# A change to a kernel

A Trainium2 kernel in raw Bass. Each change is traced through the code before it is run; then its result is given, and at the end why.

## The inputs

From the reference program:

~~~python
D_MODEL = 1024
BATCH = 1
SEQ = 512
DEPTH = 2
CHUNK = 64
HEAD_DIM = 64
ATTN_HEADS = 8
ATTN_KV_HEADS = 2
ATTN_GROUP = ATTN_HEADS // ATTN_KV_HEADS
WINDOW = 128
WINDOW_CHUNKS = WINDOW // CHUNK
HGRN_HEADS = 8
HGRN_K = 64
HGRN_V = 64
ATTN_WIDTH = ATTN_HEADS * HEAD_DIM
ATTN_KV_WIDTH = ATTN_KV_HEADS * HEAD_DIM
HGRN_KW = HGRN_HEADS * HGRN_K
HGRN_WIDTH = HGRN_HEADS * HGRN_V
MIX_WIDTH = ATTN_WIDTH + HGRN_WIDTH
IN_COLS = ATTN_WIDTH + 2 * ATTN_KV_WIDTH + 2 * HGRN_KW + 2 * HGRN_WIDTH
D_FF = 2816
REL_BUCKETS = 32
REL_MAX_DIST = 128
NORM_EPS = 1e-6
NEG_INF = -1e30
kernel_name = 'hymba_swa_sink_hgrn2_macaron_sandwich'
_drawn_inputs = setup_inputs
def setup_inputs(seed: int = 0) -> dict:
    key = jax.random.key(seed)
    ks = jax.random.split(key, 12)
    f32 = jnp.float32
    x = jax.random.normal(ks[0], (BATCH, SEQ, D_MODEL), f32)
    norm_gains = 1.0 + 0.05 * jax.random.normal(ks[1], (DEPTH, 6, D_MODEL), f32)
    w_ffn_in = jax.random.normal(ks[2], (DEPTH, 2, D_MODEL, 2 * D_FF), f32) * D_MODEL ** -0.5
    w_ffn_out = jax.random.normal(ks[3], (DEPTH, 2, D_FF, D_MODEL), f32) * D_FF ** -0.5
    w_in = jax.random.normal(ks[4], (DEPTH, D_MODEL, IN_COLS), f32) * D_MODEL ** -0.5
    w_out = jax.random.normal(ks[5], (DEPTH, MIX_WIDTH, D_MODEL), f32) * MIX_WIDTH ** -0.5
    attn_sinks = 0.5 * jax.random.normal(ks[6], (DEPTH, ATTN_HEADS), f32)
    attn_out_gain = 1.0 + 0.05 * jax.random.normal(ks[7], (DEPTH, ATTN_WIDTH), f32)
    rel_bias = 0.5 * jax.random.normal(ks[8], (REL_BUCKETS, ATTN_HEADS), f32)
    hgrn_lb_logits = 0.5 * jax.random.normal(ks[9], (DEPTH, HGRN_KW), f32)
    hgrn_norm_gain = 1.0 + 0.05 * jax.random.normal(ks[10], (DEPTH, HGRN_WIDTH), f32)
    return {'x': x, 'norm_gains': norm_gains, 'w_ffn_in': w_ffn_in, 'w_ffn_out': w_ffn_out,
            'w_in': w_in, 'w_out': w_out, 'attn_sinks': attn_sinks, 'attn_out_gain': attn_out_gain,
            'rel_bias': rel_bias, 'hgrn_lb_logits': hgrn_lb_logits, 'hgrn_norm_gain': hgrn_norm_gain}
def setup_inputs(seed=0):
    import zlib
    import numpy as np
    out = dict(_drawn_inputs(seed))
    spreads = {}
    factors = {'attn_sinks': 8.0}
    for name, (base, spread) in spreads.items():
        noise = np.random.default_rng([zlib.crc32(name.encode()), seed]).standard_normal(out[name].shape)
        drawn = base * np.exp(spread * noise) if base else spread * noise
        out[name] = __import__('jax').numpy.asarray(drawn.astype(out[name].dtype))
    for name, factor in factors.items():
        out[name] = (out[name] * factor).astype(out[name].dtype)
    return out
~~~

## The kernel

This version passes the check below. Parts that the changes do not touch are left out, as marked.

~~~python
from contextlib import ExitStack
import numpy as np
import concourse.bass as bass
from concourse import mybir
from concourse.alu_op_type import AluOpType as ALU
ACT = mybir.ActivationFunctionType
F32 = mybir.dt.float32
F32R = mybir.dt.float32r
U32 = mybir.dt.uint32
AX_X = mybir.AxisListType.X
P = 128
DEPTH, SEQ, D_MODEL, D_FF = 2, 512, 1024, 2816
HEADS, HEAD_DIM, CHUNK = 8, 64, 64
WINDOW = 2 * CHUNK
KT = D_MODEL // P
FT = D_FF // P
NT = HEADS // 2
# ... lines 18 to 21 left out
HCHUNKS = SEQ // P
# ... lines 23 to 26 left out
F, QA, Q, I = range(4)
SCORE_SETS = NLEV // 2 + 1
RELS = WINDOW + CHUNK - 1
RAW_SLOTS, SPLIT_SLOTS, PROJ_BANKS, SQ_SLOTS = 4, 2, 4, 2
TILES = 8
CW = TILES * P
DOWN_CHUNKS = -(-FT // TILES)
FFN_IN, FFN_OUT = 2 * FT, KT * DOWN_CHUNKS
KV_CHUNKS = 4
C_UP0 = 0
C_DOWN0 = C_UP0 + FFN_IN
C_KV = C_DOWN0 + FFN_OUT
C_GROUP0 = C_KV + KV_CHUNKS
C_GROUPS = C_GROUP0 + 4
C_OUT = C_GROUPS + 4 * NT
C_UP1 = C_OUT + KT
C_DOWN1 = C_UP1 + FFN_IN
LAYER_CHUNKS = C_DOWN1 + FFN_OUT
# ... lines 45 to 47 left out
J_KV = J_DOWN0 + KT
J_GROUP0 = J_KV + 2
J_GROUPS = J_GROUP0 + 4
J_OUT = J_GROUPS + 4 * NT
J_UP1 = J_OUT + KT
J_DOWN1 = J_UP1 + FFN_IN
LAYER_JOBS = J_DOWN1 + KT
Q_PRE = [0, 16, 36]
Q_YA = 24
Q_POST = [8, 28, 44]
LAYER_SQ = 52
P_GAIN, P_YA, P_YH, P_SINK, P_LB = 0, 6 * KT, 6 * KT + NT, 6 * KT + 2 * NT, 6 * KT + 3 * NT
P_COLS = P_LB + NT
# ... lines 61 to 77 left out
def build_program(nc, xT, stream, params, sinks, rel_bias, one_hot, masks, out):
    with ExitStack() as ctx:
        def sb(name, shape, dt=F32, scope=ctx):
            return scope.enter_context(nc.sbuf_tensor(name, shape, dt))
        def sem(name):
            return ctx.enter_context(nc.semaphore(name))
        X = sb("X", [P, KT, SEQ])
        HHI = sb("HHI", [P, KT, SEQ], F32R)
        HLO = sb("HLO", [P, KT, SEQ], F32R)
# ... lines 87 to 89 left out
        Y = sb("Y", [P, KT, SEQ])
        R = sb("R", [P, SEQ])
        RP = sb("RP", [P, SEQ])
        SS = sb("SS", [P, SEQ])
        SQ = sb("SQ", [P, SQ_SLOTS, SEQ])
        TMP = sb("TMP", [P, SEQ])
        UB = sb("UB", [P, SEQ])
        ones = sb("ones", [P, P])
        block_ones = sb("block_ones", [P, P])
        ident = sb("ident", [P, P])
        par = sb("par", [P, DEPTH, P_COLS])
        cur = sb("cur", [P, P_COLS])
# ... lines 102 to 110 left out
        with ExitStack() as ffn_scope:
            UHI = sb("UHI", [P, FT, SEQ], F32R, ffn_scope)
            ULO = sb("ULO", [P, FT, SEQ], F32R, ffn_scope)
        kT = sb("kT", [P, CHUNK + SEQ])
        vT = sb("vT", [P, CHUNK + SEQ])
# ... lines 116 to 119 left out
        S = sb("S", [P, 8 * WINDOW + 8])
        PT = sb("PT", [P, 8, P])
        PROJ = sb("PROJ", [P, 4, SEQ])
        GATE = sb("GATE", [P, 4, SEQ])
        BC = sb("BC", [P, SEQ])
        KK = sb("KK", [P, SEQ])
        DD = sb("DD", [P, 4, SEQ])
# ... lines 127 to 131 left out
        G = sb("G", [P, NT, SEQ])
# ... lines 133 to 135 left out
        bank = [ctx.enter_context(nc.psum_tensor(f"bank{n}", [P, SEQ], F32)) for n in range(8)]
        rel_scratch = nc.dram_tensor("rel_scratch", (CHUNK * HEADS * RELS,), F32, kind="Internal").ap()
        relT = KZ[0:CHUNK, 0:3, :].rearrange("p a b -> p (a b)")[:, 0:HEADS * RELS]
        oh_sb = QC[0:BUCKETS, 0, :, :].rearrange("p a b -> p (a b)")[:, 0:RELS]
        rel_sb = small[0:BUCKETS, 0, :]
        oh_rel = Y[0:BUCKETS, 0:3, :].rearrange("p a b -> p (a b)")[:, 0:HEADS * RELS]
        w_dma = [sem(f"w_dma{n}") for n in range(RAW_SLOTS)]
        w_hi = sem("w_hi")
        w_split = sem("w_split")
        w_used = sem("w_used")
# ... lines 146 to 152 stand in the diff
        setup_act = sem("setup_act")
        setup_pe = sem("setup_pe")
        setup_dma = sem("setup_dma")
        cur_ready = sem("cur_ready")
        x_ready = sem("x_ready")
        h_hi = sem("h_hi")
# ... lines 159 to 170 stand in the diff
        logit_ready = sem("logit_ready")
        exp_ready = sem("exp_ready")
        p_ready = sem("p_ready")
        pt_full = sem("pt_full")
        pt_ready = sem("pt_ready")
        pv_full = sem("pv_full")
        ya_ready = sem("ya_ready")
# ... lines 178 to 195 left out
        g_sig = sem("g_sig")
        ya_sum = sem("ya_sum")
        ya_r = sem("ya_r")
        yh_sq = sem("yh_sq")
        yh_sum = sem("yh_sum")
        yh_r = sem("yh_r")
        z_ready = sem("z_ready")
        z_hi = sem("z_hi")
        z_lo = sem("z_lo")
# ... lines 205 to 208 left out
        def _(sp):
            sp.dma_start(par[:], params).then_inc(const_dma, 16)
            for half in range(2):
                dst = par[half * 64:half * 64 + 64, :, P_SINK:P_SINK + NT]
                src = sinks[:, half * NT:half * NT + NT].unsqueeze(0).to_broadcast([64, DEPTH, NT])
                sp.wait_ge(const_dma, 16 * (1 + half))
                sp.dma_start(dst, src).then_inc(const_dma, 16)
# ... lines 216 to 218 left out
            sp.dma_start(X[:], xT).then_inc(const_dma, 16)
# ... lines 220 to 222 left out
            sp.dma_start(rel_scratch.rearrange("(q c) -> q c", q=CHUNK), relT).then_inc(setup_dma, 16)
            sp.wait_ge(setup_dma, 16)
            for half in range(2):
                base = half * NT * RELS + CHUNK - 1
                src = bass.AP(tensor=rel_scratch.tensor, offset=base,
                              ap=[[HEADS * RELS - 1, CHUNK], [RELS, NT], [1, WINDOW]])
                sp.dma_start(bias[half * 64:half * 64 + 64, :, :], src).then_inc(setup_dma, 16)
# ... lines 230 to 233 left out
            for k in range(KT):
                sp.wait_ge(x_ready, 8 * (3 * DEPTH) + k + 1)
                sp.dma_start(out[:, k, :], X[:, k, :]).then_inc(stored, 16)
            sp.wait_ge(stored, 16 * KT)
        @block.gpsimd
        def _(pool):
# ... lines 240 to 243 left out
            pool.drain()
            for h in range(2):
                pool.memset(block_ones[64 * h:64 * h + 64, 64 * h:64 * h + 64], 1.0)
                pool.drain()
            pool.affine_select(out=ident[:], in_=ident[:], compare_op=ALU.not_equal, fill=1.0, base=0,
                               pattern=[[-1, P]], channel_multiplier=1)
            pool.drain()
            pool.memset(small[:, 2, 0:1], 0.0).then_inc(w_split, RAW_SLOTS)
            pool.memset(small[:, 2, 1:2], 0.0).then_inc(w_used, SPLIT_SLOTS)
            pool.memset(small[:, 2, 2:3], 0.0).then_inc(proj_free, PROJ_BANKS)
            pool.memset(small[:, 2, 3:4], 0.0).then_inc(sq_free, SQ_SLOTS)
            pool.memset(small[:, 2, 4:5], 0.0).then_inc(const_ready, 1)
            def split_lo(L, c, i=0, per=0):
                n = c % RAW_SLOTS
                pool.wait_ge(w_hi, L * LAYER_CHUNKS + i * per + (c + 1))
                pool.tensor_tensor(WLO[:, n % 2, :], RAW[:, n, :], WHI[:, n % 2, :], ALU.subtract).then_inc(w_split, 1)
# ... lines 260 to 296 left out
        def _(act):
            def split_hi(L, c, i=0, per=0):
                n = c % RAW_SLOTS
                assert per % RAW_SLOTS == 0
                act.wait_ge(w_dma[n], (L * (LAYER_CHUNKS // RAW_SLOTS) + i * (per // RAW_SLOTS) + (c // RAW_SLOTS + 1)) * 16)
                act.wait_ge(w_used, L * LAYER_CHUNKS + i * per + (c + 1))
                act.activation(WHI[:, n % 2, :], RAW[:, n, :], ACT.Copy).then_inc(w_hi, 1)
            def square(L, q, src):
                act.wait_ge(sq_free, L * LAYER_SQ + (q + 1))
                act.activation(SQ[:, q % 2, :], src, ACT.Square).then_inc(sq_done, 1)
            def rsqrt_mean(dst, src, count):
# ... lines 308 to 364 stand in the diff
                    act.wait_ge(vwin_full, L * 2 + (half + 1))
                    act.activation(vwin[:, 4 * half:4 * half + 4, :].rearrange("p a b -> p (a b)"), bank[6 + half][:],
                                   ACT.Copy).then_inc(vwin_ready, 1)
                with act.Fori(0, NT) as t:
                    it = L * NT + t
                    def ahead(n):
                        split_hi(L, C_GROUPS + n + 2, t, 4)
                    def decays(n):
                        dst = DD[:, n % DD_SLOTS, :]
# ... lines 374 to 390 left out
                    act.wait_ge(proj_free, L * LAYER_JOBS + t * 4 + (J_GROUP0 + 3 + PROJ_BANKS))
                    act.activation(SIGF, PROJ[:, F, :], ACT.Sigmoid)
                    act.activation(SIGNF, PROJ[:, F, :], ACT.Sigmoid, scale=-1.0)
                    act.activation(SIGQ, PROJ[:, Q, :], ACT.Sigmoid).then_inc(sig_ready, 1)
# ... lines 395 to 405 left out
                    for half in range(2):
                        act.wait_ge(pt_full, it * 2 + (half + 1))
                        act.activation(PT[:, 4 * half:4 * half + 4, :].rearrange("p a b -> p (a b)"),
                                       bank[6 + half][:], ACT.Copy).then_inc(pt_ready, 1)
                    act.wait_ge(vtok_full, it + 1)
                    act.activation(VTOK[:].rearrange("p a b -> p (a b)"), bank[5][:], ACT.Copy).then_inc(vtok_ready, 1)
# ... lines 412 to 414 left out
                    act.wait_ge(sq_free, L * LAYER_SQ + t + (Q_YA + 2))
                    act.activation(SQ[:, 0, :], bank[4][:], ACT.Square).then_inc(sq_done, 1)
                    act.activation(Y[:, bass.ds(t, 1), :].rearrange("p a n -> p (a n)"), bank[4][:], ACT.Copy)\
                        .then_inc(ya_ready, 1)
                    act.wait_ge(kht_full, it + 1)
                    act.activation(KHT[:].rearrange("p a b -> p (a b)"), bank[6][:], ACT.Copy).then_inc(kht_ready, 1)
                    for n in range(4, STAGES):
                        decays(n)
                    ahead(2)
                    act.wait_ge(o_full, it + 1)
# ... lines 425 to 446 stand in the diff
            with act.Fori(0, DEPTH) as L:
                split_hi(L, 0)
                split_hi(L, 1)
                ffn(L, 0)
                mixer(L)
                ffn(L, 2)
        @block.tensor
        def _(pe):
            def chunk(L, c, tiles, hi, lo, b, i=0, per=0, h_sem=None, h_value=None,
                      ready=True, done=True):
                slot = c % 2
                assert per % 2 == 0
                if ready:
                    pe.wait_ge(w_split, L * LAYER_CHUNKS + i * per + (c + 1 + RAW_SLOTS))
                for at, k, first, last in tiles:
                    if h_sem is not None:
                        pe.wait_ge(h_sem, h_value + (k + 1))
                    w = slice(at * P, at * P + P)
                    pe.matmul(bank[b][:], WHI[:, slot, w], hi[:, k, :], start=first, stop=False)
                    pe.matmul(bank[b][:], WHI[:, slot, w], lo[:, k, :], start=False, stop=False)
                    ins = pe.matmul(bank[b][:], WLO[:, slot, w], hi[:, k, :], start=False, stop=last)
                if done:
                    ins.then_inc(w_used, 1)
# ... lines 470 to 521 stand in the diff
                        ins.then_inc(vwin_full, 1)
                with pe.Fori(0, NT) as t:
                    it = L * NT + t
                    def next_group(n, k0=0, k1=KT):
                        if k0 == 0:
                            bank_free(L, J_GROUPS + n, t, 4)
                        chunk(L, C_GROUPS + n, FULL[k0:k1], HHI, HLO, n, t, 4, ready=k0 == 0, done=k1 == KT)
                    def scores(l):
# ... lines 530 to 538 left out
                        for c in range(HCHUNKS):
                            for h in range(2):
                                rows = slice(64 * h, 64 * h + 64)
                                if l < NLEV:
                                    at = (l % 2) * 256 + c * 64
# ... lines 544 to 551 left out
                    pe.wait_ge(proj_free, L * LAYER_JOBS + t * 4 + (J_GROUP0 + 2 + PROJ_BANKS))
                    pe.sem_inc(held)
                    for n in range(8):
                        for h in range(2):
                            rows = slice(64 * h, 64 * h + 64)
# ... lines 557 to 575 left out
                    for n in range(8):
                        for h in range(2):
                            rows = slice(64 * h, 64 * h + 64)
# ... lines 579 to 588 left out
                    for c in range(HCHUNKS - 1):
                        for h in range(2):
                            rows = slice(64 * h, 64 * h + 64)
# ... lines 592 to 609 left out
                    for h in range(2):
                        rows = slice(64 * h, 64 * h + 64)
                        for c in range(HCHUNKS):
                            dst = bank[6][rows, c * P:c * P + P]
                            ins = pe.matmul(dst, VTOK[:, c, rows], SM[:, h, c, :], start=True, stop=(c == 0))
                            if c > 0:
                                ins = pe.matmul(dst, ST[rows, c - 1, :], QB[rows, c * P:c * P + P],
                                                start=False, stop=True)
# ... lines 618 to 628 stand in the diff
                w = slice(2 * n * RELS, 2 * (n + 1) * RELS)
                ins = pe.matmul(bank[n][0:CHUNK, 0:2 * RELS], ones[0:BUCKETS, 0:CHUNK], oh_rel[:, w], start=True, stop=True)
            ins.then_inc(setup_pe, 1)
            with pe.Fori(0, DEPTH) as L:
                ffn(L, 0)
                mixer(L)
                ffn(L, 2)
        @block.vector
        def _(dve):
            def take(L, c, dst, src, i=0, per=0, jobs_r=True):
                dve.wait_ge(w_used, L * LAYER_CHUNKS + i * per + (c + 1 + SPLIT_SLOTS))
                if jobs_r:
                    return dve.tensor_tensor(dst, src, R[:], ALU.mult)
                return dve.tensor_copy(dst, src)
            def add_square(L, q, acc, slot=None):
# ... lines 644 to 700 stand in the diff
                    lower, upper = lb[:, bass.ds(t, 1)], lb[:, bass.ds(t + NT, 1)]
                    for n in range(4):
                        take(L, C_GROUP0 + n, PROJ[:, n, :], bank[n][:], t, 4).then_inc(proj_free, 1)
                    dve.wait_ge(sig_ready, it + 1)
                    dve.tensor_scalar(SIGF, SIGF, upper, lower, ALU.mult, ALU.add)
                    dve.drain()
                    dve.tensor_scalar(SIGF, SIGF, FG_MIN, None, ALU.max).then_inc(fg_ready, 1)
                    dve.tensor_scalar(KK[:], SIGNF, upper, None, ALU.mult)
                    dve.tensor_tensor(PROJ[:, Q, :], PROJ[:, Q, :], SIGQ, ALU.mult)
# ... lines 710 to 712 left out
                    for a, z, k0 in ((0, 1, CHUNK), (1, 4, 0), (4, 8, 0)):
                        src = bank[4 + a // 4][:].rearrange("p (n k) -> p n k", n=4)[:, a % 4:a % 4 + z - a, k0:]
# ... lines 715 to 717 left out
                    dve.drain()
                    top = small[:, 0, :]
                    dve.tensor_reduce(top, Slog, AX_X, ALU.max)
                    dve.drain()
                    dve.tensor_scalar(top, top, sink, None, ALU.max)
                    dve.drain()
# ... lines 724 to 732 left out
                    total, inverse = small[:, 1, :], small[:, 2, :]
                    dve.tensor_reduce(total, Slog, AX_X, ALU.add)
                    dve.drain()
                    dve.tensor_tensor(total, total, Ssink, ALU.add)
                    dve.drain()
                    dve.reciprocal(inverse, total)
                    dve.drain()
                    dve.tensor_tensor(Slog, Slog, inverse.unsqueeze(2).to_broadcast([P, 8, WINDOW]), ALU.mult)\
                        .then_inc(p_ready, 1)
                    def stage(n):
# ... lines 743 to 748 left out
                        elif n == STAGES - 1:
                            dve.sem_inc(held)
                            dve.drain()
# ... lines 752 to 761 left out
                    def pick(n):
# ... lines 763 to 765 left out
                        for l in range(2 * n, min(2 * n + 2, NLEV)):
                            m = HALVES[l]
                            dve.drain()
                            mask = mask_sb[:, 64 * l:64 * l + 64].rearrange("p (b m) -> p b m", m=m)
                            for h in range(2):
                                at = (l - 2 * n) * 256
                                src = bank[b + h][:, at:at + 256].rearrange("p (c b m) -> p c b m", c=HCHUNKS, m=m)
                                dst = SM[:, h, :, :].rearrange("p c (b u m) -> p c b u m", u=2, m=m)[:, :, :, 1, :]
                                ins = dve.copy_predicated(dst, mask.unsqueeze(1).to_broadcast([P, HCHUNKS, 64 // m, m]), src)
                        if 2 * n >= NLEV:
                            dve.drain()
# ... lines 777 to 782 left out
                    dve.wait_ge(sq_done, L * LAYER_SQ + t + (Q_YA + 1))
                    dve.tensor_tensor(RP[:], RP[:], SQ[:, 0, :], ALU.add).then_inc(sq_free, 1)
# ... lines 785 to 787 left out
                    for c in range(1, HCHUNKS - 1):
                        dve.drain()
# ... lines 790 to 797 left out
                    stage(8)
                    pick(2)
                    pick(3)
                for n in range(NT):
                    take(L, C_GROUPS + 4 * (NT - 1) + n, G[:, n, :], bank[n][:]).then_inc(proj_free, 1)
                def z_low(k):
# ... lines 804 to 826 stand in the diff
            dve.drain()
            dve.tensor_tensor(lbw[:, 0, :], par[:, 0, P_LB:P_LB + NT], top, ALU.subtract)
            dve.tensor_tensor(lbw[:, 1, :], par[:, 1, P_LB:P_LB + NT], top, ALU.subtract).then_inc(setup, 1)
            for h in range(HEADS):
                ins = dve.tensor_scalar(oh_rel[:, h * RELS:h * RELS + RELS], oh_sb, rel_sb[:, h:h + 1], None, ALU.mult)
            ins.then_inc(setup, 1)
            dve.wait_ge(setup_act, 1)
            dve.tensor_tensor(lbw[:, 4, :], lbw[:, 2, :], lbw[:, 3, :], ALU.add)
            dve.drain()
            dve.reciprocal(lbw[:, 5, :], lbw[:, 4, :])
            dve.drain()
            dve.tensor_tensor(lbw[:, 0, :], lbw[:, 2, :], lbw[:, 5, :], ALU.mult)
            dve.tensor_tensor(lbw[:, 1, :], lbw[:, 3, :], lbw[:, 5, :], ALU.mult)
            dve.drain()
            dve.tensor_tensor(lb_all[:, 0, 0:NT], lbw[:, 0, :], lbw[:, 0, :], ALU.subtract)
            dve.tensor_tensor(lbw[:, 1, :], lbw[:, 0, :], lbw[:, 1, :], ALU.add)
            dve.drain()
            dve.tensor_tensor(lb_all[:, 1, 0:NT], lbw[:, 1, :], lbw[:, 0, :], ALU.subtract)
            dve.drain()
            dve.tensor_scalar(lb_all[:, :, NT:], lb_all[:, :, 0:NT], -1.0, 1.0, ALU.mult, ALU.add)
            dve.wait_ge(setup_pe, 1)
# ... lines 848 to 856 stand in the diff
                dve.drain()
                for s in (0, 2):
                    g = cur[:, P_GAIN + (2 * s + 1) * KT:P_GAIN + (2 * s + 2) * KT]
                    ins = dve.tensor_scalar(g, g, 0.5, None, ALU.mult)
                ins.then_inc(cur_ready, 1)
                ffn(L, 0)
# ... lines 863 to 865 left out
YH_BANK = [5, 6, 7, 4]
def weight_stream(w_ffn_in, w_ffn_out, w_in, w_out):
    def columns(w):
        k, n = w.shape[0] // P, w.shape[1] // P
        return w.reshape(k, P, n, P).transpose(2, 1, 0, 3)
    def chunks(tiles, sizes):
        n = tiles.shape[0]
        out = np.zeros((n, len(sizes), P, TILES, P), tiles.dtype)
        at = 0
        for j, size in enumerate(sizes):
# ... lines 876 to 881 stand in the diff
        w = w.reshape(shape[:axis] + (HEADS, HEAD_DIM) + shape[axis + 1:])
        return np.take(w, order, axis=axis).reshape(shape)
    width, kv = HEADS * HEAD_DIM, 2 * HEAD_DIM
    parts = []
    for layer in range(DEPTH):
# ... lines 887 to 893 stand in the diff
        w = w_in[layer]
        at = 0
        cut = []
        for size in (width, kv, kv, width, width, width, width):
# ... lines 898 to 909 stand in the diff
    return out
def kernel(x, norm_gains, w_ffn_in, w_ffn_out, w_in, w_out, attn_sinks, attn_out_gain,
           rel_bias, hgrn_lb_logits, hgrn_norm_gain):
    import concourse.bacc as bacc
    from concourse.bass_utils import run_bass_kernel_spmd
    def by_partition(a):
        a = np.asarray(a)
        return a.reshape(DEPTH, -1, P).transpose(2, 0, 1)
# ... lines 918 to 939 left out
~~~

## The check

Each version is built for the chip and then run in the instruction-level simulator with its race detector on. The run must end, and the outputs must be finite and agree with the reference within bounds. A version can fail by a data race, a semaphore race, a deadlock, NaN or inf, wrong values, a read of memory that it has not written, or a refusal by the build. The simulator fills memory that was never written with NaN and refuses most reads of bytes that still belong to an earlier tile.

## Change 1, to the kernel above

~~~diff
--- before.py
+++ after.py
@@ -146,7 +146,6 @@
         proj_free = sem("proj_free")
         sq_done = sem("sq_done")
         sq_free = sem("sq_free")
-        start_credit = sem("start_credit")
         const_dma = sem("const_dma")
         const_ready = sem("const_ready")
         setup = sem("setup")
@@ -159,12 +158,12 @@
         h_lo = sem("h_lo")
         pre_sum = sem("pre_sum")
         pre_r = sem("pre_r")
-        post_sum = sem("post_sum")
         post_r = sem("post_r")
         silu_ready = sem("silu_ready")
         u_ready = sem("u_ready")
         u_hi = sem("u_hi")
         u_lo = sem("u_lo")
+        pad_ready = sem("pad_ready")
         vwin_full = sem("vwin_full")
         vwin_ready = sem("vwin_ready")
         qk_full = sem("qk_full")
@@ -308,57 +307,70 @@
                 act.activation(dst, src, ACT.Ln, scale=1.0 / count, bias=eps[:, 0:1])
                 act.drain()
                 return act.activation(dst, dst, ACT.Exp, scale=-0.5)
-            def pre(L, s):
+            def pre(L, s, c0):
                 gain = cur[:, P_GAIN + 2 * s * KT:]
                 if s == 0:
                     act.wait_ge(cur_ready, L + 1)
                 for k in range(KT):
                     act.wait_ge(x_ready, (L * 3 + s) * 8 + (k + 1))
                     act.activation(HHI[:, k, :], X[:, k, :], ACT.Copy, scale=gain[:, k:k + 1]).then_inc(h_hi, 1)
-                for k in range(KT):
-                    square(L, Q_PRE[s] + k, X[:, k, :])
+                    if k > 0:
+                        square(L, Q_PRE[s] + k - 1, X[:, k - 1, :])
+                    if k in (3, 5):
+                        split_hi(L, c0 + (k + 1) // 2)
+                square(L, Q_PRE[s] + KT - 1, X[:, KT - 1, :])
+                split_hi(L, c0 + 4)
                 act.wait_ge(pre_sum, L * 3 + (s + 1))
                 rsqrt_mean(R[:], bank[4][:], D_MODEL).then_inc(pre_r, 1)
-            def post(L, s):
-                act.wait_ge(post_sum, L * 3 + (s + 1))
-                rsqrt_mean(RP[:], bank[4][:], D_MODEL).then_inc(post_r, 1)
-            def down(L, s, c0, j0, per, tail_ahead=True):
+            def down(L, s, c0, j0, per, tail_ahead=True, k_outer=False):
                 def body(i, last):
                     for b in range(4):
                         for n in range(per):
-                            if not (last and not tail_ahead and b == 3 and n >= per - 2):
+                            if k_outer and i == 0:
+                                if b == 0:
+                                    split_hi(L, c0 + 5)
+                            elif not (last and not tail_ahead and b == 3 and n >= per - 2):
                                 split_hi(L, c0 + b * per + n + 2, i, 4 * per)
-                        act.wait_ge(proj_free, L * LAYER_JOBS + i * 4 + (j0 + b + 1 + PROJ_BANKS))
                         q = Q_POST[s] + b
+                        if last and b == 3:
+                            act.wait_ge(w_used, L * LAYER_CHUNKS + (c0 + KT * per + SPLIT_SLOTS))
+                            src = bank[3][:]
+                        else:
+                            act.wait_ge(proj_free, L * LAYER_JOBS + i * 4 + (j0 + b + 1 + PROJ_BANKS))
+                            src = Y[:, i * 4 + b, :]
                         act.wait_ge(sq_free, L * LAYER_SQ + i * 4 + (q + 1))
-                        act.activation(SQ[:, q % 2, :], Y[:, bass.ds(i * 4 + b, 1), :].rearrange("p a n -> p (a n)")
-                                       if not isinstance(i, int) else Y[:, i * 4 + b, :], ACT.Square)\
-                            .then_inc(sq_done, 1)
+                        act.activation(SQ[:, q % 2, :], src, ACT.Square).then_inc(sq_done, 1)
                 body(0, False)
                 body(1, True)
-                post(L, s)
+                act.wait_ge(sq_free, L * LAYER_SQ + (Q_POST[s] + KT + SQ_SLOTS))
+                rsqrt_mean(RP[:], bank[4][:], D_MODEL).then_inc(post_r, 1)
             def ffn(L, s):
                 c0, j0, c1, j1 = ((C_UP0, J_UP0, C_DOWN0, J_DOWN0), None, (C_UP1, J_UP1, C_DOWN1, J_DOWN1))[s]
                 f = s // 2
                 act.preload_act_table_set("natural_log_exp_and_others")
-                pre(L, s)
+                pre(L, s, c0)
                 act.preload_act_table_set("silu_and_others")
-                with act.Fori(0, FT // 2) as i:
+                def body(i, first):
                     for b in range(2):
                         n = (L * 2 + f) * FT + i * 2 + (b + 1)
-                        split_hi(L, c0 + 2 * b + 2, i, 4)
-                        split_hi(L, c0 + 2 * b + 3, i, 4)
+                        if not first:
+                            split_hi(L, c0 + 2 * b + 2, i, 4)
+                            split_hi(L, c0 + 2 * b + 3, i, 4)
+                        elif b == 0:
+                            split_hi(L, c0 + 5)
                         act.wait_ge(proj_free, L * LAYER_JOBS + i * 4 + (j0 + 2 * b + 1 + PROJ_BANKS))
                         act.activation(TMP[:], TMP[:], ACT.Silu).then_inc(silu_ready, 1)
                         act.wait_ge(u_ready, n)
-                        act.activation(UHI[:, bass.ds(i * 2 + b, 1), :].rearrange("p a n -> p (a n)"), UB[:], ACT.Copy)\
-                            .then_inc(u_hi, 1)
+                        u = UHI[:, b, :] if first else UHI[:, bass.ds(i * 2 + b, 1), :].rearrange("p a n -> p (a n)")
+                        act.activation(u, UB[:], ACT.Copy).then_inc(u_hi, 1)
+                body(0, True)
+                with act.Fori(1, FT // 2) as i:
+                    body(i, False)
                 act.preload_act_table_set("natural_log_exp_and_others")
                 down(L, s, c1, j1, DOWN_CHUNKS, tail_ahead=(s == 0))
             def mixer(L):
-                pre(L, 1)
-                for n in range(KV_CHUNKS):
-                    split_hi(L, C_KV + n + 2)
+                pre(L, 1, C_KV)
+                split_hi(L, C_KV + 5)
                 for n in range(4):
                     split_hi(L, C_GROUP0 + n + 2)
                 for half in range(2):
@@ -425,22 +437,30 @@
                     act.activation(Y[:, bass.ds(t + NT, 1), :].rearrange("p a n -> p (a n)"), bank[6][:], ACT.Copy)\
                         .then_inc(o_ready, 1)
                     ahead(3)
+                def z_high(k):
+                    act.wait_ge(z_ready, L * KT + (k + 1))
+                    act.activation(HHI[:, k, :], Y[:, k, :], ACT.Copy).then_inc(z_hi, 1)
                 act.wait_ge(ya_sum, L + 1)
                 rsqrt_mean(RP[:], bank[4][:], ACT_WIDTH).then_inc(ya_r, 1)
                 for t in range(NT):
+                    z_high(t)
                     act.wait_ge(o_ready, (L + 1) * NT)
                     act.activation(DD[:, t, :], Y[:, NT + t, :], ACT.Square).then_inc(yh_sq, 1)
                 for t in range(NT):
                     act.wait_ge(yh_sum, L * NT + (t + 1))
                     rsqrt_mean(DD[:, t, :], bank[YH_BANK[t]][:], HEAD_DIM).then_inc(yh_r, 1)
                 act.preload_act_table_set("sigmoid_and_others")
-                act.wait_ge(proj_free, L * LAYER_JOBS + (J_OUT + PROJ_BANKS))
-                act.activation(GATE[:], G[:], ACT.Sigmoid).then_inc(g_sig, 1)
-                for k in range(KT):
-                    act.wait_ge(z_ready, L * KT + (k + 1))
-                    act.activation(HHI[:, k, :], Y[:, k, :], ACT.Copy).then_inc(z_hi, 1)
+                for t in range(NT):
+                    act.wait_ge(proj_free, L * LAYER_JOBS + (J_OUT + PROJ_BANKS))
+                    act.activation(GATE[:, t, :], G[:, t, :], ACT.Sigmoid).then_inc(g_sig, 1)
+                split_hi(L, C_OUT + 2)
+                for k in range(NT, KT):
+                    z_high(k)
+                    if k == 5:
+                        split_hi(L, C_OUT + 3)
+                split_hi(L, C_OUT + 4)
                 act.preload_act_table_set("natural_log_exp_and_others")
-                down(L, 1, C_OUT, J_OUT, 1)
+                down(L, 1, C_OUT, J_OUT, 1, k_outer=True)
             act.preload_act_table_set("natural_log_exp_and_others")
             act.wait_ge(setup, 1)
             act.activation(lbw[:, 2:4, :], lbw[:, 0:2, :], ACT.Exp).then_inc(setup_act, 1)
@@ -470,52 +490,65 @@
             def bank_free(L, j, i=0, per=0, back=PROJ_BANKS):
                 pe.wait_ge(proj_free, L * LAYER_JOBS + i * per + (j + 1 + PROJ_BANKS - back))
             FULL = [(k, k, k == 0, k == KT - 1) for k in range(KT)]
+            def four(L, c0, banks, h_sem, h_value, between=None):
+                for k in range(KT):
+                    for j in range(4):
+                        chunk(L, c0 + k // 2, [(k % 2 * 4 + j, k, k == 0, k == KT - 1)], HHI, HLO, banks[j],
+                              h_sem=h_sem if j == 0 else None, h_value=h_value,
+                              ready=k % 2 == 0 and j == 0, done=k % 2 == 1 and j == 3)
+                        if between is not None:
+                            between(k, j)
             def total(src, b, squares, done, lhs=None):
                 pe.wait_ge(*squares)
                 pe.matmul(bank[b][:], (lhs or ones)[:], src, start=True, stop=True).then_inc(done, 1)
             def pre_total(L, s):
-                total(SS[:], 4, (sq_free, L * LAYER_SQ + (Q_PRE[s] + KT + SQ_SLOTS)), pre_sum)
-            def down(L, s, c0, j0, width, hi, lo, h=None):
+                def at(k, j):
+                    if (k, j) == (KT - 1, 1):
+                        total(SS[:], 4, (sq_free, L * LAYER_SQ + (Q_PRE[s] + KT + SQ_SLOTS)), pre_sum)
+                return at
+            def down(L, s, c0, j0, width, hi, lo, h=None, k_outer=None):
                 per = -(-width // TILES)
-                for i in range(2):
-                    for b in range(4):
-                        bank_free(L, j0 + 4 * i + b)
-                        for n in range(per):
-                            tiles = [(k - n * TILES, k, k == 0, k == width - 1)
-                                     for k in range(n * TILES, min(width, (n + 1) * TILES))]
-                            first = h is not None and i == 0 and b == 0
-                            chunk(L, c0 + (4 * i + b) * per + n, tiles, hi, lo, b,
-                                  h_sem=h[0] if first else None, h_value=h[1] if first else None)
-                total(SS[:], 4, (sq_free, L * LAYER_SQ + (Q_POST[s] + KT + SQ_SLOTS)), post_sum)
+                for m in range(KT):
+                    b = m % 4
+                    if k_outer is not None and m < 4:
+                        if m == 0:
+                            bank_free(L, j0 + 3)
+                            four(L, c0, range(4), *h, between=k_outer)
+                        continue
+                    bank_free(L, j0 + m)
+                    for n in range(per):
+                        tiles = [(k - n * TILES, k, k == 0, k == width - 1)
+                                 for k in range(n * TILES, min(width, (n + 1) * TILES))]
+                        c = c0 + m * per + n
+                        if m < KT - 1 or n < per - 1:
+                            first = h is not None and m == 0
+                            chunk(L, c, tiles, hi, lo, b, h_sem=h[0] if first else None, h_value=h[1] if first else None)
+                        else:
+                            chunk(L, c, tiles[:-1], hi, lo, b, done=False)
+                            pe.wait_ge(sq_free, L * LAYER_SQ + (Q_POST[s] + KT - 1 + SQ_SLOTS))
+                            pe.matmul(bank[4][:], ones[:], SS[:], start=True, stop=False)
+                            chunk(L, c, tiles[-1:], hi, lo, b, ready=False)
+                pe.wait_ge(sq_done, L * LAYER_SQ + (Q_POST[s] + KT))
+                pe.matmul(bank[4][:], ones[:], SQ[:, (Q_POST[s] + KT - 1) % 2, :], start=False, stop=True).then_inc(sq_free, 1)
             def ffn(L, s):
                 c0, j0, c1, j1 = ((C_UP0, J_UP0, C_DOWN0, J_DOWN0), None, (C_UP1, J_UP1, C_DOWN1, J_DOWN1))[s]
-                h_value = (L * 3 + s) * 8
-                def body(i, first):
-                    for b in range(2):
-                        for g in range(2):
-                            n = 2 * b + g
-                            bank_free(L, j0 + n, i, 4)
-                            chunk(L, c0 + n, FULL, HHI, HLO, n, i, 4,
-                                  h_lo if first and n == 0 else None, h_value)
-                        if first and b == 0:
-                            pre_total(L, s)
-                body(0, True)
+                bank_free(L, j0 + 3)
+                four(L, c0, range(4), h_lo, (L * 3 + s) * 8, pre_total(L, s))
                 with pe.Fori(1, FT // 2) as i:
-                    body(i, False)
-                pe.wait_ge(u_lo, (L * 2 + (s // 2 + 1)) * FT)
-                down(L, s, c1, j1, FT, UHI, ULO)
+                    for n in range(4):
+                        bank_free(L, j0 + n, i, 4)
+                        chunk(L, c0 + n, FULL, HHI, HLO, n, i, 4)
+                down(L, s, c1, j1, FT, UHI, ULO, (u_lo, (L * 2 + s // 2) * FT))
             def mixer(L):
-                for n in range(KV_CHUNKS):
+                bank_free(L, J_KV, back=1)
+                four(L, C_KV, range(4), h_lo, (L * 3 + 1) * 8, pre_total(L, 1))
+                for n in range(4):
                     if n % 2 == 0:
-                        bank_free(L, J_KV + n // 2)
-                    ks = [(k - 4 * (n % 2), k, k == 0, k == KT - 1) for k in range(4 * (n % 2), 4 * (n % 2) + 4)]
-                    chunk(L, C_KV + n, ks, HHI, HLO, n // 2, h_sem=h_lo if n < 2 else None, h_value=(L * 3 + 1) * 8)
-                    if n == 1:
-                        pre_total(L, 1)
-                for n in range(4):
-                    bank_free(L, J_GROUP0 + n, back=2 if n < 2 else 4)
-                    chunk(L, C_GROUP0 + n, FULL, HHI, HLO, n)
-                pe.wait_ge(proj_free, L * LAYER_JOBS + (J_KV + 2 + PROJ_BANKS))
+                        bank_free(L, J_KV + 1 + n // 2, back=1)
+                    ks = FULL[4 * (n % 2):4 * (n % 2) + 4]
+                    chunk(L, C_GROUP0 + n, [(k - ks[0][1], k, first, last) for _, k, first, last in ks],
+                          HHI, HLO, 2 + n // 2)
+                pe.wait_ge(pad_ready, L + 1)
                 for n in range(8):
                     ins = pe.transpose(bank[6 + n // 4][:, (n % 4) * P:(n % 4) * P + P], vT[:, CHUNK * n:CHUNK * n + P], ident[:])
                     if n % 4 == 3:
@@ -618,11 +651,10 @@
                     ins.then_inc(o_full, 1)
                     next_group(3, 7, 8)
                 total(RP[:], 4, (sq_free, L * LAYER_SQ + (Q_YA + NT + SQ_SLOTS)), ya_sum)
-                for t in range(NT):
-                    if YH_BANK[t] == 4:
-                        pe.wait_ge(ya_r, L + 1)
-                    total(DD[:, t, :], YH_BANK[t], (yh_sq, L * NT + (t + 1)), yh_sum, block_ones)
-                down(L, 1, C_OUT, J_OUT, KT, HHI, HLO, (z_lo, L * 8))
+                def yh_total(k, j):
+                    if k < NT and j == 3:
+                        total(DD[:, k, :], YH_BANK[k], (yh_sq, L * NT + (k + 1)), yh_sum, block_ones)
+                down(L, 1, C_OUT, J_OUT, KT, HHI, HLO, (z_lo, L * 8), k_outer=yh_total)
             pe.wait_ge(const_ready, 1)
             pe.wait_ge(setup, 2)
             for n in range(4):
@@ -644,57 +676,77 @@
                 dve.drain()
                 dve.wait_ge(sq_done, L * LAYER_SQ + (q + 1))
                 dve.tensor_tensor(acc, acc, SQ[:, q % 2 if slot is None else slot, :], ALU.add).then_inc(sq_free, 1)
-            def pre(L, s):
+            def low(L, s, k):
                 gain = cur[:, P_GAIN + 2 * s * KT:]
+                dve.wait_ge(h_hi, (L * 3 + s) * 8 + (k + 1))
+                dve.scalar_tensor_tensor(out=HLO[:, k, :], in0=X[:, k, :], scalar=gain[:, k:k + 1],
+                                         in1=HHI[:, k, :], op0=ALU.mult, op1=ALU.subtract).then_inc(h_lo, 1)
+            def pre(L, s, tile=lambda k: None):
                 for k in range(KT):
-                    dve.wait_ge(h_hi, (L * 3 + s) * 8 + (k + 1))
-                    dve.scalar_tensor_tensor(out=HLO[:, k, :], in0=X[:, k, :], scalar=gain[:, k:k + 1],
-                                             in1=HHI[:, k, :], op0=ALU.mult, op1=ALU.subtract).then_inc(h_lo, 1)
-                dve.memset(SS[:], 0.0)
-                for k in range(KT):
-                    add_square(L, Q_PRE[s] + k, SS[:])
+                    tile(k)
+                    if k == 0:
+                        dve.memset(SS[:], 0.0)
+                    if k > 0:
+                        low(L, s, k - 1)
+                    if k > 1:
+                        add_square(L, Q_PRE[s] + k - 2, SS[:])
+                low(L, s, KT - 1)
+                add_square(L, Q_PRE[s] + KT - 2, SS[:])
+                add_square(L, Q_PRE[s] + KT - 1, SS[:])
                 dve.wait_ge(pre_r, L * 3 + (s + 1))
                 dve.memset(SS[:], 0.0)
-            def down(L, s, c0, j0, per):
+            def down(L, s, c0, j0, per, k_outer=False):
                 for m in range(KT):
-                    take(L, c0 + m * per + per - 1, Y[:, m, :], bank[m % 4][:], jobs_r=False).then_inc(proj_free, 1)
-                    if m > 0:
-                        add_square(L, Q_POST[s] + m - 1, SS[:])
-                add_square(L, Q_POST[s] + KT - 1, SS[:])
+                    c = c0 + 3 if k_outer and m < 4 else c0 + m * per + per - 1
+                    if m == KT - 1:
+                        dve.wait_ge(sq_done, L * LAYER_SQ + (Q_POST[s] + KT))
+                    take(L, c, Y[:, m, :], bank[m % 4][:], jobs_r=False).then_inc(proj_free, 1)
+                    if m < KT - 1:
+                        add_square(L, Q_POST[s] + m, SS[:])
+                dve.wait_ge(post_r, L * 3 + (s + 1))
+            def residual(s, k):
                 gain = cur[:, P_GAIN + (2 * s + 1) * KT:]
-                dve.wait_ge(post_r, L * 3 + (s + 1))
-                for k in range(KT):
-                    dve.scalar_tensor_tensor(out=Y[:, k, :], in0=Y[:, k, :], scalar=gain[:, k:k + 1],
-                                             in1=RP[:], op0=ALU.mult, op1=ALU.mult)
-                    dve.drain()
-                    dve.tensor_tensor(X[:, k, :], X[:, k, :], Y[:, k, :], ALU.add).then_inc(x_ready, 1)
+                dve.scalar_tensor_tensor(out=Y[:, k, :], in0=Y[:, k, :], scalar=gain[:, k:k + 1],
+                                         in1=RP[:], op0=ALU.mult, op1=ALU.mult)
+                dve.drain()
+                dve.tensor_tensor(X[:, k, :], X[:, k, :], Y[:, k, :], ALU.add).then_inc(x_ready, 1)
             def ffn(L, s):
                 c0, j0, c1, j1 = ((C_UP0, J_UP0, C_DOWN0, J_DOWN0), None, (C_UP1, J_UP1, C_DOWN1, J_DOWN1))[s]
-                pre(L, s)
-                with dve.Fori(0, FT // 2) as i:
+                if s == 0:
+                    pre(L, s)
+                else:
+                    pre(L, s, lambda k: residual(s - 1, k))
+                def body(i, first):
                     for b in range(2):
                         n = (L * 2 + s // 2) * FT + i * 2 + (b + 1)
                         dve.drain()
-                        take(L, c0 + 2 * b, TMP[:], bank[2 * b][:], i, 4).then_inc(proj_free, 1)
-                        take(L, c0 + 2 * b + 1, UB[:], bank[2 * b + 1][:], i, 4).then_inc(proj_free, 1)
+                        take(L, c0 + (3 if first else 2 * b), TMP[:], bank[2 * b][:], i, 4).then_inc(proj_free, 1)
+                        take(L, c0 + (3 if first else 2 * b + 1), UB[:], bank[2 * b + 1][:], i, 4).then_inc(proj_free, 1)
                         dve.drain()
                         dve.wait_ge(silu_ready, n)
                         dve.tensor_tensor(UB[:], UB[:], TMP[:], ALU.mult).then_inc(u_ready, 1)
                         dve.wait_ge(u_hi, n)
-                        dve.tensor_tensor(ULO[:, bass.ds(i * 2 + b, 1), :].rearrange("p a n -> p (a n)"), UB[:],
-                                          UHI[:, bass.ds(i * 2 + b, 1), :].rearrange("p a n -> p (a n)"), ALU.subtract)\
-                            .then_inc(u_lo, 1)
+                        hi, lo = ((a[:, b, :] if first else a[:, bass.ds(i * 2 + b, 1), :].rearrange("p a n -> p (a n)"))
+                                  for a in (UHI, ULO))
+                        dve.tensor_tensor(lo, UB[:], hi, ALU.subtract).then_inc(u_lo, 1)
+                body(0, True)
+                with dve.Fori(1, FT // 2) as i:
+                    body(i, False)
                 down(L, s, c1, j1, DOWN_CHUNKS)
+                if s == 2:
+                    for k in range(KT):
+                        residual(s, k)
             def mixer(L):
+                pre(L, 1, lambda k: residual(0, k))
+                for n, buf in enumerate((kT, vT)):
+                    take(L, C_KV + 3, buf[:, CHUNK:], bank[2 + n][:]).then_inc(proj_free, 1)
+                dve.memset(kT[:, 0:CHUNK], 0.0)
+                dve.memset(vT[:, 0:CHUNK], 0.0).then_inc(pad_ready, 1)
                 for buf in (KZ, SM):
                     dve.memset(buf[:], 0.0)
-                for buf in (kT, vT):
-                    dve.memset(buf[:, 0:CHUNK], 0.0)
-                pre(L, 1)
-                take(L, C_KV + 1, kT[:, CHUNK:], bank[0][:]).then_inc(proj_free, 1)
-                take(L, C_KV + 3, vT[:, CHUNK:], bank[1][:]).then_inc(proj_free, 1)
                 dve.memset(RP[:], 0.0)
                 chunked = lambda a: a.rearrange("p (c j) -> p c j", c=HCHUNKS)
+                dve.wait_ge(setup_dma, 48)
                 with dve.Fori(0, NT) as t:
                     it = L * NT + t
                     sink = cur[:, bass.ds(t + P_SINK, 1)]
@@ -804,23 +856,25 @@
                     dve.wait_ge(z_hi, L * KT + (k + 1))
                     dve.tensor_tensor(HLO[:, k, :], Y[:, k, :], HHI[:, k, :], ALU.subtract).then_inc(z_lo, 1)
                 dve.wait_ge(ya_r, L + 1)
-                for k in range(NT):
-                    dve.scalar_tensor_tensor(out=Y[:, k, :], in0=Y[:, k, :], scalar=cur[:, P_YA + k:P_YA + k + 1],
-                                             in1=RP[:], op0=ALU.mult, op1=ALU.mult).then_inc(z_ready, 1)
-                dve.wait_ge(g_sig, L + 1)
-                for k in range(NT):
-                    dve.tensor_tensor(G[:, k, :], G[:, k, :], GATE[:, k, :], ALU.mult)
-                for k in range(NT):
-                    z_low(k)
-                for k in range(NT):
-                    dve.wait_ge(yh_r, L * NT + (k + 1))
-                    dve.scalar_tensor_tensor(out=Y[:, NT + k, :], in0=Y[:, NT + k, :], scalar=cur[:, P_YH + k:P_YH + k + 1],
-                                             in1=DD[:, k, :], op0=ALU.mult, op1=ALU.mult)
-                    dve.drain()
-                    dve.tensor_tensor(Y[:, NT + k, :], Y[:, NT + k, :], G[:, k, :], ALU.mult).then_inc(z_ready, 1)
-                for k in range(NT):
-                    z_low(NT + k)
-                down(L, 1, C_OUT, J_OUT, 1)
+                for k in range(KT):
+                    if k == NT:
+                        z_low(k - 1)
+                    if k < NT:
+                        dve.scalar_tensor_tensor(out=Y[:, k, :], in0=Y[:, k, :], scalar=cur[:, P_YA + k:P_YA + k + 1],
+                                                 in1=RP[:], op0=ALU.mult, op1=ALU.mult).then_inc(z_ready, 1)
+                    else:
+                        n = k - NT
+                        dve.wait_ge(yh_r, L * NT + (n + 1))
+                        dve.scalar_tensor_tensor(out=Y[:, k, :], in0=Y[:, k, :], scalar=cur[:, P_YH + n:P_YH + n + 1],
+                                                 in1=DD[:, n, :], op0=ALU.mult, op1=ALU.mult)
+                        dve.wait_ge(g_sig, L * NT + (n + 1))
+                        dve.tensor_tensor(G[:, n, :], G[:, n, :], GATE[:, n, :], ALU.mult)
+                        dve.drain()
+                        dve.tensor_tensor(Y[:, k, :], Y[:, k, :], G[:, n, :], ALU.mult).then_inc(z_ready, 1)
+                    if k > 0 and k != NT:
+                        z_low(k - 1)
+                z_low(KT - 1)
+                down(L, 1, C_OUT, J_OUT, 1, k_outer=True)
             dve.wait_ge(const_dma, 16 * 7)
             top = lbw[:, 4, :]
             dve.tensor_tensor(top, par[:, 0, P_LB:P_LB + NT], par[:, 1, P_LB:P_LB + NT], ALU.max)
@@ -848,9 +902,9 @@
             for n in range(4):
                 ins = dve.tensor_copy(relT[:, 2 * n * RELS:2 * (n + 1) * RELS], bank[n][0:CHUNK, 0:2 * RELS])
             ins.then_inc(setup, 1)
-            dve.wait_ge(setup_dma, 48)
             dve.wait_ge(const_ready, 1)
             dve.memset(TMP[:, 0:1], 0.0).then_inc(x_ready, KT)
+            dve.drain()
             with dve.Fori(0, DEPTH) as L:
                 dve.tensor_copy(cur[:], par[:, bass.ds(L, 1), :].rearrange("p a n -> p (a n)"))
                 dve.tensor_copy(lb[:], lb_all[:, bass.ds(L, 1), :].rearrange("p a n -> p (a n)"))
@@ -876,6 +930,8 @@
             out[:, j, :, :size, :] = tiles[:, :, at:at + size, :]
             at += size
         return out.reshape(n * len(sizes), P, CW)
+    def k_outer(tiles):
+        return tiles.reshape(4, P, 4, 2, P).transpose(2, 1, 3, 0, 4).reshape(4, P, CW)
     def paired(w, axis):
         order = [t + NT * half for t in range(NT) for half in range(2)]
         shape = w.shape
@@ -887,7 +943,8 @@
         def ffn(j):
             gate_up = columns(w_ffn_in[layer, j])
             order = [n for m in range(FT) for n in (m, FT + m)]
-            parts.append(chunks(gate_up[order], [TILES]))
+            parts.append(k_outer(gate_up[order[:4]]))
+            parts.append(chunks(gate_up[order[4:]], [TILES]))
             sizes = [min(TILES, FT - n * TILES) for n in range(DOWN_CHUNKS)]
             parts.append(chunks(columns(w_ffn_out[layer, j]), sizes))
         ffn(0)
@@ -898,12 +955,14 @@
             cut.append(w[:, at:at + size])
             at += size
         qa, ka, va, qh, fh, ih, gh = cut
-        parts.append(chunks(columns(np.concatenate([ka, va], axis=1)), [4, 4]))
         group = [columns(a) for a in (fh, paired(qa, 1), qh, ih)]
-        parts.append(chunks(np.stack(group, axis=1).reshape((-1,) + group[0].shape[1:]), [TILES]))
+        parts.append(k_outer(np.stack([group[F][0], group[QA][0], columns(ka)[0], columns(va)[0]])))
+        parts.append(chunks(np.stack([group[Q][0], group[I][0]]), [4, 4]))
+        parts.append(chunks(np.stack([g[1:] for g in group], axis=1).reshape((-1,) + group[0].shape[1:]), [TILES]))
         parts.append(chunks(columns(gh), [TILES]))
         rows = np.concatenate([paired(w_out[layer, :width], 0), w_out[layer, width:]], axis=0)
-        parts.append(chunks(columns(rows), [TILES]))
+        parts.append(k_outer(columns(rows)[:4]))
+        parts.append(chunks(columns(rows)[4:], [TILES]))
         ffn(1)
     out = np.concatenate(parts, axis=0)
     assert out.shape == (DEPTH * LAYER_CHUNKS, P, CW)
~~~

### Trace

1. Hunks in order.
 - Semaphores: `start_credit` and `post_sum` go, `pad_ready` comes.
 - ACT `pre`: squares and `split_hi` interleaved with the HHI copies.
 - ACT `down`: the last square reads `bank[3]`, and the rsqrt waits on `sq_free`.
 - ACT `ffn`: first trip peeled.
 - ACT mixer: `z_high` earlier, four `g_sig`.
 - PE: `four` (k-outer, banks 0-3), totals interleaved, bank 4 in two matmuls, KV/group banks re-dealt.
 - DVE: `low`, `residual`, deferred residuals, pad and KZ/SM memsets later, `setup_dma` wait moved.
 - Host: `k_outer` layouts.

2. Chunk constants: C_DOWN0=44, C_KV=68, C_GROUP0=72, C_GROUPS=76, C_OUT=92, C_UP1=100, 168 per layer. The host emits 4+40 for up, 24 for down, 4+4+12+4 for KV, groups and gate, 4+4 for out. All match.

3. Does the `k_outer` layout match PE? (4,P,8,P) is viewed as (j,p,kk,k2,col) and transposed to (kk,p,k2,j,col). Tile index is k2*4+j in chunk kk. PE uses `c0 + k // 2` and `k % 2 * 4 + j`. k=5, j=2: chunk 2, tile 6 on both sides. Up columns are `order[:4]` = 0, FT, 1, FT+1, giving banks 0..3 gate, up, gate, up, as the takes expect.

4. Mixer banks. The KV chunks give F, QA, K, V in banks 0..3. DVE takes K from bank 2 and V from bank 3 after `C_KV + 3`. PE then waits `bank_free(L, J_KV + 1 + n // 2, back=1)`. For n=0 that is J_KV+1 real takes (K gone), and for n=2 it is J_KV+2. Q goes to bank 2 in two four-tile chunks, I to bank 3; `chunks(..., [4, 4])` packs them at 0..3 and the tuple uses k minus ks[0][1]. `take(C_GROUP0 + n)` for banks 2 and 3 waits for 3 and 4 group chunks, where 2 and 4 are needed. Values and order agree.

5. Are ACT splits in sequence? ffn: 0 and 1, then c0+2 at k=3, c0+3 at k=5, c0+4, c0+5 in the peeled trip, and i=1 starts at c0+6. i=10 ends at c0+45, the second down chunk. The s=0 tail splits C_KV and C_KV+1; `pre` adds +2,+3,+4, then +5, then C_GROUP0+2..5, and `ahead(0)` begins at C_GROUPS+2. Out: +2,+3,+4,+5, then i=1 gives +6..+9, the last two being C_UP1 and its successor. None is missed or doubled.

6. Can `pre` deadlock? ACT at k=3 needs chunk c0 used, hence `h_lo` 1 and 2. DVE issues low(1) in its trip 2, before residual(3), and it needs only HHI[1]. Square 2 needs one real free: DVE has add_square(0) in trip 2. At k=5 chunk c0+1 needs low(2) and low(3), in trips 3 and 4. c0+4 needs k=4,5. `pre_total` stands at (7,1), after c0+3 was split; its squares finish without `pre_r`. c0+5 is split after `pre_r` and needs c0+3, which PE ends unaided. No cycle.

7. DVE same-engine reads: low(k-1) reads X[k-1], written a trip earlier, with residual(k)'s `dve.drain()` between. low(7) follows add_square(5), which begins with a drain. The Skill's VectorE page says the pipeline flush alone is no data fence; these are explicit drains. Before the first layer's copies a new `dve.drain()` also stands.

8. Down tail. DVE adds squares 0..6 into SS. PE waits `sq_free` for seven real frees, then starts bank 4 with SS, finishes bank 3, waits `sq_done` for the eighth and adds SQ slot (Q_POST+7)%2=1. ACT wrote slot 1 after real frees reached Q_POST+6, so square 5 had left it. Is the second bank 4 matmul an accumulation? `start=False`, and the start between them goes only to bank 3 or nowhere (the last tile is k=21 or k=7, `first` false), so bank 4's bits stay set, matching the PSUM rule of the Trainium skill.

9. ACT reads `bank[3]` while DVE would take it: a collision? DVE at m=7 waits `sq_done` Q_POST+8, which the ACT read increments. ACT itself waits for all chunks in `w_used`. PE refills bank 3 only after `proj_free`. The three engines are serialized there.

10. `sq_free` now has PE as an incrementer. Its eighth increment follows seven DVE ones by PE's wait; later DVE increments come after `post_r`, and ACT gives that after waiting for all eight. No threshold can be met by a different increment. For C_KV-2/-1, PE's late wait needs square 6 only, already issued by ACT before the last splits, so the tail has no cycle.

11. u_lo: the m=0 job waits h_value+k+1 for k up to 21, then all are ready. ULO follows UHI through `u_hi`, so both operands exist.

12. Output projection. ya_sum comes after `next_group(3, 7, 8)`, so rewriting HHI/HLO after it is free of PE reads. DVE z_ready 1, 2, then z_low(0); ACT z_high(0), square, z_high(1): each advances the other. PE k=0..3 need chunks +0,+1 only, already split, and issue the four yh totals; ACT then does rsqrt and sigmoids, then split +2 (chunk +0 used). k=4,5 need z_lo 5,6; +3 needs chunk +1; +4 needs k=4,5, with z_low(5) in DVE trip 6. Bank 4 for t=3 is written after z_lo, which follows `ya_r`. DVE reads `g_sig` L*4+n+1, four increments per layer.

13. Pads: `pad_ready` is on the vT memset, behind both takes and the kT memset on VectorE's FIFO queue. PE waits it before the transposes and every later use in the head loop. kT/vT overlay the closed ffn_scope buffers; the takes follow pre, after the down matmuls.

14. The moved `dve.wait_ge(setup_dma, 48)` is the sharpest place. relT lives in KZ and the scratch DMA reads it; KZ is memset before the wait, and UHI/ULO may overlay KZ. What orders the DMA first? sp executes `sp.wait_ge(setup_dma, 16)` before the bias DMAs and lines 230-233. The weight stream's issue is left out. If it stands in those four lines, w_dma, split, PE, `w_used` and the DVE take chain the read before the memset; only a few preloaded chunks could escape that, and reaching the mixer needs 68 plus more. No printed line contradicts this, though none shows it. bias is used only after 48 = 16+2*16, now before the head loop. KZ/SM writers in the loop hang on DVE's takes; their lines are partly left out.

15. R, RP, SS: R is rewritten after pre_sum, past the last take. RP is rewritten by the post rsqrt after residual(s-1) on DVE. The SS memset in pre follows `post_r`, after PE read it. x_ready counts: 8 initial, then 8 per residual set, so pre(L,s) waits (3L+s)*8+k+1, and the store waits 48+k+1.

16. Weighed: counts, banks, layouts and order close. The riskiest new access is `dve.memset(buf[:], 0.0)` on KZ over relT; it rests on `sp.wait_ge(setup_dma, 16)` ahead of a weight stream that is not printed. The expectation is that the version passes, with a small remainder for a race there or in unseen pool lines.

Verdict before the run: it passes the check (chance of passing: 86 in 100).

### Result

The version passed the check.

## Why change 1 passed

A near version failed with a data race:

~~~text
PsumBankConflict: PSUM bank conflict (core 0): Activation READ(bank3) and the earlier DVE READ(bank3) both use PSUM bank 3, partitions 0-31, and nothing orders them: the earlier instruction is DVE instruction #149 and engine Activation is only synchronized with DVE instructions through #148.
Prior Instruction I-4696 : DVE TensorCopy wait:S[w_used]>=R[DVE_tmp_4693] out=[dt.float32@Y_set+3584:[[4096, 128], [1, 512]]] in=[dt.float32@bank3_set:[[512, 128], [1, 512]]]  update:S[proj_free]++1
[cut]
~~~

From that version to this one:

~~~diff
--- before.py
+++ after.py
@@ -699,4 +699,6 @@
                 for m in range(KT):
                     c = c0 + 3 if k_outer and m < 4 else c0 + m * per + per - 1
+                    if m == KT - 1:
+                        dve.wait_ge(sq_done, L * LAYER_SQ + (Q_POST[s] + KT))
                     take(L, c, Y[:, m, :], bank[m % 4][:], jobs_r=False).then_inc(proj_free, 1)
                     if m < KT - 1:
@@ -856,4 +858,6 @@
                 dve.wait_ge(ya_r, L + 1)
                 for k in range(KT):
+                    if k == NT:
+                        z_low(k - 1)
                     if k < NT:
                         dve.scalar_tensor_tensor(out=Y[:, k, :], in0=Y[:, k, :], scalar=cur[:, P_YA + k:P_YA + k + 1],
@@ -868,5 +872,5 @@
                         dve.drain()
                         dve.tensor_tensor(Y[:, k, :], Y[:, k, :], G[:, n, :], ALU.mult).then_inc(z_ready, 1)
-                    if k > 0:
+                    if k > 0 and k != NT:
                         z_low(k - 1)
                 z_low(KT - 1)
~~~

The sharpest place is the last square of `down`. ACT no longer reads `Y` there but `src = bank[3][:]`, while DVE copies the same bank into `Y[:, 7, :]`. Both are released by the same `w_used` count, so nothing else orders the two reads. The line that keeps them apart is `dve.wait_ge(sq_done, L * LAYER_SQ + (Q_POST[s] + KT))` at `m == KT - 1`: the ACT read of bank 3 raises `sq_done` to that value.

The near version lacks that line. Its message names the pair: Activation READ(bank3) and a DVE TensorCopy from `bank3_set` to `Y_set+3584`, which is 7 * 512, so m = 7. The rule comes from the message and from the Trainium skill's PSUM page: two engines may not use one bank and quadrant together, two reads included.

The other differing lines put `z_low(3)` before the k = 4 waits. In the near order DVE waits for `g_sig`. ACT gives `g_sig` after four `yh_r`, the fourth needs the PE total at k = 3, and PE waits there for the `z_lo` that `z_low(3)` raises. By the code that is a cycle (not run; the message shows only the bank conflict).

On a chip. No chip run of this version is shown, and a pass in the simulator leaves that open.

The trace in hindsight. The forecast was right. Step 9 decided it: it asked about the ACT and DVE reads of bank 3 and closed them with the `sq_done` wait. Step 12 found the output projection free of deadlock but did not name `z_low(3)` ahead of the k = 4 waits, which is what breaks the cycle there. Step 14 rested on left-out lines: the weight stream's issue and some KZ and SM writers. The pass settles for the simulator that the relT read and the KZ memset do not race; it does not show which unseen line orders them. Step 16 ranked that place as the riskiest, above the bank 3 reads on which the near version failed.

To carry over. When a change makes one engine read a PSUM bank that another engine also evacuates, look for a semaphore between the two reads, since a shared wait on the producer does not order them. When one matmul loop is interleaved with reductions, follow each wait through all engines at the trip where the phase changes.
